# Pacing of the second-half adaLN modulation generator across the per-head GLA loop

A Trainium2 kernel in Tile, reviewed for correctness before it was run.

## The reference

~~~python
import jax, jax.numpy as jnp
from jax import lax
import numpy as np
D_MODEL = 1024
BATCH = 1
SEQ = 1024
DEPTH = 1
GRID_W = 64
CTX_LEN = 256
GLA_HEADS = 4
GLA_DK = D_MODEL // 2
GLA_DV = D_MODEL
GLA_HK = GLA_DK // GLA_HEADS
GLA_HV = GLA_DV // GLA_HEADS
GLA_RANK = 16
GLA_GATE_NORM = 16.0
GLA_CHUNK = 64
CONV_CH = D_MODEL
CONV_K = 3
N_EXPERTS = 16
EC_CAPACITY = 2
D_EXPERT = 2 * D_MODEL
N_MOD = 6
EPS = 1e-6
P_IN = 2 * GLA_DK + 2 * GLA_DV + 2 * GLA_RANK + 3 * CONV_CH + 2 * D_MODEL
kernel_name = "hybrid_gla_shortconv_ecmoe_dit"
def rms_norm(x, g):
    xf = x.astype(jnp.float32)
    y = xf * lax.rsqrt(jnp.mean(xf * xf, axis=-1, keepdims=True) + EPS)
    return (y * g.astype(jnp.float32)).astype(x.dtype)
def adaln(cond, w_ada, b_ada):
    mod = jax.nn.silu(cond) @ w_ada + b_ada
    return [m[:, None, :] for m in jnp.split(mod, N_MOD, axis=-1)]
def modulate(h, shift, scale):
    return h * (1.0 + scale) + shift
def to_heads(t, hd):
    return t.reshape(t.shape[0], t.shape[1], GLA_HEADS, hd).transpose(0, 2, 1, 3)
def project(h, w_in, w_a_up, b_a):
    z = h @ w_in
    offs = np.cumsum([GLA_DK, GLA_DK, GLA_DV, GLA_DV, GLA_RANK, GLA_RANK,
                      CONV_CH, CONV_CH, CONV_CH, D_MODEL])
    q, k, v, g, lr_f, lr_b, u, bg, cg, r_gla, r_conv = jnp.split(z, offs, axis=-1)
    la_f = jax.nn.log_sigmoid(lr_f @ w_a_up[0] + b_a[0]) / GLA_GATE_NORM
    la_b = jax.nn.log_sigmoid(lr_b @ w_a_up[1] + b_a[1]) / GLA_GATE_NORM
    q = to_heads(q * (GLA_HK ** -0.5), GLA_HK)
    return (q, to_heads(k, GLA_HK), to_heads(v, GLA_HV), g,
            to_heads(la_f, GLA_HK), to_heads(la_b, GLA_HK), u, bg, cg, r_gla, r_conv)
def gla_chunked(q, k, v, log_a, s0):
    bsz, h, n, _ = q.shape
    dv = v.shape[-1]
    nc = n // GLA_CHUNK
    rs = lambda t: t.astype(jnp.float32).reshape(bsz, h, nc, GLA_CHUNK, t.shape[-1])
    q, k, v, log_a = rs(q), rs(k), rs(v), rs(log_a)
    b = jnp.cumsum(log_a, axis=-2)
    b_last = b[..., -1:, :]
    q_in = q * jnp.exp(b)
    k_in = k * jnp.exp(-b)
    k_dec = k * jnp.exp(b_last - b)
    mask = jnp.tril(jnp.ones((GLA_CHUNK, GLA_CHUNK), dtype=bool))
    scores = jnp.where(mask, jnp.einsum('bhcld,bhcmd->bhclm', q_in, k_in), 0.0)
    o_intra = jnp.einsum('bhclm,bhcme->bhcle', scores, v)
    u = jnp.einsum('bhcld,bhcle->bhcde', k_dec, v)
    decay = jnp.exp(b_last[..., 0, :])
    def step(s, inp):
        dec_c, u_c = inp
        return dec_c[..., None] * s + u_c, s
    s_fin, s_prev = lax.scan(step, s0.astype(jnp.float32),
                             (jnp.moveaxis(decay, 2, 0), jnp.moveaxis(u, 2, 0)))
    s_prev = jnp.moveaxis(s_prev, 0, 2)
    o = o_intra + jnp.einsum('bhcld,bhcde->bhcle', q_in, s_prev)
    return o.reshape(bsz, h, n, dv), s_fin
def gla_final_state(k, v, log_a):
    k, v, log_a = k.astype(jnp.float32), v.astype(jnp.float32), log_a.astype(jnp.float32)
    b = jnp.cumsum(log_a, axis=2)
    return jnp.einsum('bhnd,bhne->bhde', k * jnp.exp(b[:, :, -1:, :] - b), v)
def centred_conv3(u, w):
    up = jnp.pad(u, [(0, 0)] * (u.ndim - 2) + [(1, 1), (0, 0)])
    return up[..., :-2, :] * w[0] + up[..., 1:-1, :] * w[1] + up[..., 2:, :] * w[2]
def flip_seq(t):
    return jnp.flip(t, axis=2)
def token_mixer(proj, grid_rows, s0_f, s0_b, gla_norm_g, gla_w_o, conv_w, conv_w_out, merge_w_out):
    q, k, v, g, la_f, la_b, u, bg, cg, r_gla, r_conv = proj
    bsz, n, _ = u.shape
    dt = u.dtype
    o_f, s_f = gla_chunked(q, k, v, la_f, s0_f)
    o_b, s_b = gla_chunked(flip_seq(q), flip_seq(k), flip_seq(v), flip_seq(la_b), s0_b)
    o = o_f + flip_seq(o_b)
    o = rms_norm(o, gla_norm_g).transpose(0, 2, 1, 3).reshape(bsz, n, GLA_DV).astype(dt)
    y_gla = (o * jax.nn.silu(g)) @ gla_w_o
    cu = cg * u
    if grid_rows is None:
        conv = centred_conv3(cu, conv_w)
    else:
        conv = centred_conv3(cu.reshape(bsz, grid_rows, GRID_W, CONV_CH), conv_w).reshape(bsz, n, CONV_CH)
    y_conv = (bg * conv) @ conv_w_out
    merged = jax.nn.sigmoid(r_gla) * y_gla + jax.nn.sigmoid(r_conv) * y_conv
    return merged @ merge_w_out, s_f, s_b
def context_states(proj):
    _, k, v, _, la_f, la_b = proj[:6]
    s_f = gla_final_state(k, v, la_f)
    s_b = gla_final_state(flip_seq(k), flip_seq(v), flip_seq(la_b))
    return s_f, s_b
def expert_choice_ffn(h, w_router, w_gate, w_up, w_down):
    bsz, n, d = h.shape
    cap = EC_CAPACITY * n // N_EXPERTS
    aff = jax.nn.softmax((h @ w_router).astype(jnp.float32), axis=-1)
    gates, idx = lax.top_k(jnp.swapaxes(aff, 1, 2), cap)
    xe = jax.vmap(lambda hb, ib: hb[ib])(h, idx)
    hid = jax.nn.silu(jnp.einsum('becd,edf->becf', xe, w_gate)) * jnp.einsum('becd,edf->becf', xe, w_up)
    ye = jnp.einsum('becf,efd->becd', hid, w_down) * gates[..., None].astype(h.dtype)
    return jax.vmap(lambda yb, ib: jnp.zeros((n, d), yb.dtype).at[ib.reshape(-1)].add(yb.reshape(-1, d)))(ye, idx)
def setup_inputs(seed: int = 0) -> dict:
    key = jax.random.key(seed)
    ks = jax.random.split(key, 21)
    D = D_MODEL
    def nrm(k, shape, s):
        return jax.random.normal(k, shape, jnp.float32) * s
    return {
        "x": nrm(ks[0], (BATCH, SEQ, D), 1.0),
        "c": nrm(ks[1], (BATCH, D), 1.0),
        "ctx": nrm(ks[2], (BATCH, CTX_LEN, D), 1.0),
        "c_ctx": nrm(ks[3], (D,), 1.0),
        "w_ada": nrm(ks[4], (DEPTH, D, N_MOD * D), 0.5 * D ** -0.5),
        "b_ada": nrm(ks[5], (DEPTH, N_MOD * D), 0.01),
        "norm1_g": 1.0 + nrm(ks[6], (DEPTH, D), 0.05),
        "norm2_g": 1.0 + nrm(ks[7], (DEPTH, D), 0.05),
        "w_in": nrm(ks[8], (DEPTH, D, P_IN), D ** -0.5),
        "gla_w_a_up": nrm(ks[9], (DEPTH, 2, GLA_RANK, GLA_DK), GLA_RANK ** -0.5),
        "gla_b_a": nrm(ks[10], (DEPTH, 2, GLA_DK), 0.1),
        "gla_norm_g": 1.0 + nrm(ks[11], (DEPTH, GLA_HV), 0.05),
        "gla_w_o": nrm(ks[12], (DEPTH, GLA_DV, D), GLA_DV ** -0.5),
        "conv_w": nrm(ks[13], (DEPTH, CONV_K, CONV_CH), CONV_K ** -0.5),
        "conv_w_out": nrm(ks[14], (DEPTH, CONV_CH, D), CONV_CH ** -0.5),
        "merge_w_out": nrm(ks[15], (DEPTH, D, D), D ** -0.5),
        "router_w": nrm(ks[16], (DEPTH, D, N_EXPERTS), D ** -0.5),
        "exp_w_gate": nrm(ks[17], (DEPTH, N_EXPERTS, D, D_EXPERT), D ** -0.5),
        "exp_w_up": nrm(ks[18], (DEPTH, N_EXPERTS, D, D_EXPERT), D ** -0.5),
        "exp_w_down": nrm(ks[19], (DEPTH, N_EXPERTS, D_EXPERT, D), D_EXPERT ** -0.5),
        "final_g": 1.0 + nrm(ks[20], (D,), 0.05),
    }
def reference(x, c, ctx, c_ctx, w_ada, b_ada, norm1_g, norm2_g, w_in, gla_w_a_up, gla_b_a,
              gla_norm_g, gla_w_o, conv_w, conv_w_out, merge_w_out, router_w,
              exp_w_gate, exp_w_up, exp_w_down, final_g):
    bsz, n, _ = x.shape
    rows = n // GRID_W
    c_ctx_b = jnp.broadcast_to(c_ctx, c.shape)
    for i in range(DEPTH):
        sh1, sc1, gt1, sh2, sc2, gt2 = adaln(c, w_ada[i], b_ada[i])
        csh1, csc1, cgt1, csh2, csc2, cgt2 = adaln(c_ctx_b, w_ada[i], b_ada[i])
        mixer_w = (gla_norm_g[i], gla_w_o[i], conv_w[i], conv_w_out[i], merge_w_out[i])
        hc = modulate(rms_norm(ctx, norm1_g[i]), csh1, csc1)
        pc = project(hc, w_in[i], gla_w_a_up[i], gla_b_a[i])
        if i < DEPTH - 1:
            zero_state = jnp.zeros((bsz, GLA_HEADS, GLA_HK, GLA_HV), jnp.float32)
            yc, s_f, s_b = token_mixer(pc, None, zero_state, zero_state, *mixer_w)
        else:
            s_f, s_b = context_states(pc)
        h = modulate(rms_norm(x, norm1_g[i]), sh1, sc1)
        y, _, _ = token_mixer(project(h, w_in[i], gla_w_a_up[i], gla_b_a[i]), rows, s_f, s_b, *mixer_w)
        x = x + gt1 * y
        h = modulate(rms_norm(x, norm2_g[i]), sh2, sc2)
        x = x + gt2 * expert_choice_ffn(h, router_w[i], exp_w_gate[i], exp_w_up[i], exp_w_down[i])
        if i < DEPTH - 1:
            ctx = ctx + cgt1 * yc
            hc = modulate(rms_norm(ctx, norm2_g[i]), csh2, csc2)
            ctx = ctx + cgt2 * expert_choice_ffn(hc, router_w[i], exp_w_gate[i], exp_w_up[i], exp_w_down[i])
    return rms_norm(x, final_g)
_drawn_inputs = setup_inputs
def setup_inputs(seed=0):
    import zlib
    import numpy as np
    out = dict(_drawn_inputs(seed))
    spreads = {}
    factors = {'ctx': 5.584,
     'c_ctx': 8.0,
     'b_ada': 5.036,
     'norm2_g': 4.853,
     'gla_w_a_up': 2.853,
     'gla_b_a': 8.0,
     'gla_norm_g': 8.0}
    for name, (base, spread) in spreads.items():
        noise = np.random.default_rng([zlib.crc32(name.encode()), seed]).standard_normal(out[name].shape)
        drawn = base * np.exp(spread * noise) if base else spread * noise
        out[name] = __import__('jax').numpy.asarray(drawn.astype(out[name].dtype))
    for name, factor in factors.items():
        out[name] = (out[name] * factor).astype(out[name].dtype)
    return out
~~~

## The kernel before

This version produced NaN or inf:

~~~text
NonfiniteError: mod_d_1277 has 512 nan elements, 16.666666666666664%
~~~

Parts that the change does not touch are left out, as marked.

~~~python
from contextlib import ExitStack
import concourse.bass as bass
import concourse.tile as tile
from concourse import mybir
from concourse.masks import make_identity
from concourse._compat import with_exitstack
F32 = mybir.dt.float32
F32R = mybir.dt.float32r
I32 = mybir.dt.int32
U32 = mybir.dt.uint32
U8 = mybir.dt.uint8
BF16 = mybir.dt.bfloat16
AF = mybir.ActivationFunctionType
OP = mybir.AluOpType
AX = mybir.AxisListType
D = 1024
N = 1024
NCTX = 256
KT = 8
H = 4
DK = 128
DV = 256
C = 128
NCH = N // C
NE = 16
CAP = 128
DE = 2048
EPS = 1e-6
O_Q, O_K, O_V, O_G, O_LR, O_U, O_BG, O_CG, O_RG, O_RC = 0, 512, 1024, 2048, 3072, 3104, 4128, 5152, 6176, 7200
@with_exitstack
def block_kernel(ctx: ExitStack, tc, x, c, cx, c_ctx, w_ada, b_ada, norm1_g, norm2_g, w_in, w_a_up, b_a,
# ... lines 32 to 34 left out
    V, S, G, T = nc.vector, nc.scalar, nc.gpsimd, nc.tensor
# ... lines 36 to 39 left out
    def open_pool(name, side="left", bufs=1):
        cm = tc.tile_pool(name=name, bufs=bufs, side=side, reuse_waits="tile")
# ... lines 42 to 44 left out
    dram = ctx.enter_context(tc.tile_pool(name="dram", bufs=1, space=bass.MemoryType.DRAM))
    psum = ctx.enter_context(tc.tile_pool(name="psum", bufs=8, space=bass.MemoryType.PSUM))
    const = ctx.enter_context(tc.tile_pool(name="const", bufs=1))
    const.tile([128, 40], F32, name="pad")
    top = ctx.enter_context(tc.tile_pool(name="top", bufs=1, side="right"))
    top.tile([128, 56], F32, name="pad")
    small = ctx.enter_context(tc.tile_pool(name="small", bufs=2))
    xpool = ctx.enter_context(tc.tile_pool(name="xp", bufs=8))
    wp, wts = open_pool("wts")
    nx = [0]
    def X(name, dt=F32R):
        i = nx[0] % 8
        nx[0] += 1
        return xpool.tile([128, 2048], dt, name=name, tag="X" if i > 1 else "X2", bufs=6 if i > 1 else 2)
    def ps(name="ps"):
        return psum.tile([128, 512], F32, name=name, tag="ps")
# ... lines 61 to 106 left out
    WRAW, WHL = 3, 3
    def w_load(u):
        src, nk, cols, scale = u
        raw = wts.tile([128, 1024], F32, name="wraw", tag="wraw", bufs=WRAW)
        nc.sync.dma_start(raw.rearrange("p (k c) -> p k c", k=nk), src.rearrange("(k p) c -> p k c", p=128))
        return raw
    def w_halve(u, raw):
# ... lines 114 to 117 left out
        hi = wts.tile([128, 1024], F32R, name="whi", tag="whi", bufs=WHL)
        lo = wts.tile([128, 1024], F32R, name="wlo", tag="wlo", bufs=WHL)
# ... lines 120 to 151 left out
    BASE = len(units)
# ... lines 153 to 162 left out
    mhalf = const.tile([128, 8], F32, name="mhalf")
    V.memset(mhalf, -0.5)
    def rstd_of(dst, ssq, n, cols, eng=None):
        a = small.tile([128, cols], F32, name="rs_a", tag="rs_a", bufs=4)
        r = small.tile([128, cols], F32, name="rs_r", tag="rs_r", bufs=4)
        t = small.tile([128, cols], F32, name="rs_t", tag="rs_t", bufs=4)
# ... lines 169 to 175 left out
    ident = const.tile([128, 128], F32, name="ident")
    make_identity(nc, ident)
    ones = const.tile([128, 128], F32, name="ones")
    V.memset(ones, 1.0)
    jm = small.tile([128, 2, 128], I32, name="jm", bufs=1)
    G.iota(jm, pattern=[[0, 2], [1, 128]], base=0, channel_multiplier=-1)
    maskf = const.tile([128, 256], U8, name="maskf")
    maskb = const.tile([128, 256], U8, name="maskb")
    V.tensor_scalar(maskf, jm.rearrange("p a b -> p (a b)"), 0, None, op0=OP.is_ge)
    V.tensor_scalar(maskb, jm.rearrange("p a b -> p (a b)"), 0, None, op0=OP.is_le)
    vrow = small.tile([128, 128], F32, name="vrow", bufs=1)
    V.memset(vrow, 0.0)
    r0 = 0
    VO = {}
# ... lines 190 to 202 left out
    vec = const.tile([128, 128], F32, name="vec")
# ... lines 204 to 206 left out
    cS = const.tile([128, 2, KT], F32, name="cS")
    sg_ = small.tile([128, 2 * KT], F32, name="sg_")
# ... lines 209 to 213 left out
    gpool.tile([128, 56], F32, name="pad")
    hp, gw = open_pool("gw", "right")
    hpool = gw
    GB = 15
    def g4(name, dt=F32):
        return gw.tile([128, N], dt, name=name, tag="g4", bufs=GB)
    def g2(name, dt=F32):
        return gw.tile([128, 512], dt, name=name, tag="g2", bufs=5)
# ... lines 222 to 227 left out
    def norm_rows(xs):
        for xt in xs:
            sq = gw.tile([128, D], BF16, name="sq", tag="g2", bufs=5)
            ssq = small.tile([128, 1], F32, name="ssq_h", tag="ssq_h")
            S.activation(sq, xt, AF.Square, accum_out=ssq)
            rs = small.tile([128, 1], F32, name="rs_h", tag="rs_h")
# ... lines 234 to 248 left out
    y_d = dram.tile([8, 128, N], F32, name="y_d")
# ... lines 250 to 260 left out
    lrraw = hpool.tile([128, KT, 32], F32, name="lrraw")
# ... lines 262 to 270 left out
    smask = gpool.tile([128, N + 1], BF16, name="smask")
    G.memset(smask, 1.0)
    G.memset(smask[:, 0:N + 1:C], 0.0)
    AFZ = [gpool.tile([128, 256], F32, name=f"az{d}") for d in range(2)]
    for d in range(2):
        G.memset(AFZ[d], 0.0)
    mod = const.tile([128, 16, 2], F32, name="mod")
    G1 = const.tile([128, KT, 2], F32, name="G1")
    cS32 = hpool.tile([128, KT, 32], F32, name="cS32")
    G.memset(cS32, 0.0)
    V.tensor_copy(cS32[:, :, 0:2], cS.rearrange("p a k -> p k a"))
    def ada_mm(j):
# ... lines 283 to 286 left out
        a = hpool.tile([128, 256], F32, name="ada", tag="A", bufs=2)
        V.tensor_copy(a, p[:, :256])
        return a
    def ada_cols(j, a):
# ... lines 291 to 293 left out
        t = small.tile([128, 2, 2], F32, name="adat", tag="adat")
# ... lines 295 to 321 left out
    wa = gpool.tile([96, 2, 512], F32R, name="wa")
# ... lines 323 to 369 left out
    def after(e):
        o1 = small.tile([128, 1], F32, name="o1", tag="o1")
# ... lines 372 to 378 left out
    lrc = hpool.tile([96, NCTX], F32R, name="lrc")
    SCX = gpool.tile([128, 2, H, DV], F32, name="SCX")
# ... lines 381 to 383 left out
    def ctx_decay():
# ... lines 385 to 406 left out
        for d in range(2):
            last = NCTX - 1 if d == 0 else 0
            bl = small.tile([128, H], F32, name="bl", tag="bl")
# ... lines 410 to 466 left out
    lrx = gpool.tile([96, N], F32R, name="lrx")
# ... lines 468 to 482 left out
        S.copy(vt[t2 // 2][:, (t2 % 2) * 512:(t2 % 2 + 1) * 512], p)
    wv = get_m()
    vt = [xl[0], None]
    value_block(wv, vt, 0)
    drain(lh, 3)
    drain(cd, 1)
    value_block(wv, vt, 1)
    drain(lh)
    low_rank(lambda k: hs(k, 512, 1024), 512, lrx[:, 512:1024])
    drain(cd)
    og_d = dram.tile([8, 128, N], F32, name="og_d")
    sig_d = dram.tile([2, 8, 128, N], F32, name="sig_d")
    MID, LAST = (C // 2 - 1, C // 2), (C - 1, 0)
    def head_decay(h, E, RC, S0):
        am, pp = [], []
        for d in range(2):
            a, m = g4("ld_a"), g4("ld_m")
            for f in range(2):
                p = ps()
                decay_mm(lrx[:, f * 512:(f + 1) * 512], d, h, p)
                decay_in(a[:, f * 512:(f + 1) * 512], m[:, f * 512:(f + 1) * 512], p, d, h)
            am.append((a, m))
        for d in range(2):
            S.activation(am[d][0], am[d][0], AF.Exp, scale=-1.0)
        o1 = after(am[1][0])
        yield
        for d in range(2):
            a, m = am[d]
            S.activation(a, a, AF.Ln, bias=o1)
            V.tensor_sub(m, m, a)
            scan(a, m, smask[:, d:N + d], d)
            b3 = a.rearrange("p (c s) -> p c s", s=C)
            mid, last = b3[:, :, MID[d]], b3[:, :, LAST[d]]
            m3 = m.rearrange("p (c s) -> p c s", s=C)
            r = small.tile([128, NCH + 1], F32, name="rc", tag=f"rc{d}")
            V.tensor_sub(r[:, :NCH], last, mid)
            if d == 0:
                V.tensor_add(r[:, 0:NCH - 1], r[:, 0:NCH - 1], mid[:, 1:NCH])
                V.tensor_copy(r[:, NCH:], mid[:, 0:1])
            else:
                V.tensor_add(r[:, 1:NCH], r[:, 1:NCH], mid[:, 0:NCH - 1])
                V.tensor_copy(r[:, NCH:], mid[:, NCH - 1:NCH])
            V.tensor_tensor(m3, b3, mid[:, :, None].to_broadcast([128, NCH, C]), op=OP.subtract)
            RC.append(r)
            yield
        for d in range(2):
            a, m = am[d]
            r = RC[d]
            S.activation(r, r, AF.Exp, scale=1.0 / 16)
            S.activation(a, m, AF.Exp, scale=1.0 / 16)
            S.activation(m, m, AF.Exp, scale=-1.0 / 16)
            E.append((a, m))
        yield
    def head_start(h, RC, S0):
        for d in range(2):
            r = RC[d]
            s0 = gw.tile([128, DV], F32, name="s0", tag="sf" if d == 0 else "s0b", bufs=4 if d == 0 else 1)
            V.tensor_scalar(s0, SCX[:, d, h, :], r[:, NCH:], None, op0=OP.mult)
            S0.append(s0)
    def head_core(h, E, RC, S0, vtile, o, ssq):
        qin, kin = [E[0][0], E[1][0]], [E[0][1], E[1][1]]
        def decay_keys(d):
            kd = g4("kd")
            c0 = 0 if d == 0 else 1
            kd3, ki3 = kd.rearrange("p (c s) -> p c s", s=C), kin[d].rearrange("p (c s) -> p c s", s=C)
            V.tensor_tensor(kd3[:, c0:c0 + NCH - 1], ki3[:, c0:c0 + NCH - 1],
                            RC[d][:, c0:c0 + NCH - 1, None].to_broadcast([128, NCH - 1, C]), op=OP.mult)
            return kd
        def to_tokens(kd, kt, lo_, hi_):
            p = ps()
            for c_ in range(lo_, hi_):
                T.transpose(p[:, (c_ % 4) * 128:(c_ % 4 + 1) * 128], kd[:, c_ * 128:(c_ + 1) * 128], ident)
            S.copy(kt[:, lo_ * 128:hi_ * 128], p[:, (lo_ % 4) * 128:(lo_ % 4 + hi_ - lo_) * 128])
        def outer(kt, c_, p):
            T.matmul(p, kt[:, c_ * 128:(c_ + 1) * 128], vtile(c_), start=True, stop=True)
        def update(d, c_, p, s_in, s_out):
            V.scalar_tensor_tensor(s_out, s_in, RC[d][:, c_:c_ + 1], p, op0=OP.mult, op1=OP.add)
        kdb = decay_keys(1)
        yield
        ktb = g4("kt")
        to_tokens(kdb, ktb, 4, 8)
        to_tokens(kdb, ktb, 1, 4)
        kdf = decay_keys(0)
        yield
        sb_ = [g4("sb0"), g4("sb1")]
        SB = [sb_[c_ // 4][:, (c_ % 4) * 256:(c_ % 4 + 1) * 256] for c_ in range(NCH - 1)] + [S0[1]]
        for g in ((7, 6), (5, 4), (3, 2), (1,)):
            p = ps()
            for i, c_ in enumerate(g):
                outer(ktb, c_, p[:, i * 256:(i + 1) * 256])
            for i, c_ in enumerate(g):
                update(1, c_, p[:, i * 256:(i + 1) * 256], SB[c_], SB[c_ - 1])
            if g[0] == 5:
                yield
        ktf = g4("kt")
        to_tokens(kdf, ktf, 0, 4)
        to_tokens(kdf, ktf, 4, 7)
        yield
        SF = [S0[0]]
        def scores(j2):
            pa = ps()
            for d in range(2):
                for j in range(2):
                    c_ = 2 * j2 + j
                    T.matmul(pa[:, (2 * d + j) * 128:(2 * d + j + 1) * 128], kin[d][:, c_ * 128:(c_ + 1) * 128],
                             qin[d][:, c_ * 128:(c_ + 1) * 128], start=True, stop=True)
            for d in range(2):
                V.copy_predicated(AFZ[d], maskf if d == 0 else maskb, pa[:, d * 256:(d + 1) * 256])
            A = gw.tile([128, 256], F32, name="A", tag="A", bufs=2)
            V.tensor_add(A, AFZ[0], AFZ[1])
            return A
        def forward(j2):
            p = ps()
            cs = [c_ for c_ in (2 * j2, 2 * j2 + 1) if c_ < NCH - 1]
            for i, c_ in enumerate(cs):
                outer(ktf, c_, p[:, i * 256:(i + 1) * 256])
            for i, c_ in enumerate(cs):
                sn = gw.tile([128, DV], F32, name="sf", tag="sf", bufs=4)
                update(0, c_, p[:, i * 256:(i + 1) * 256], SF[c_], sn)
                SF.append(sn)
        A = scores(0)
        yield
        forward(0)
        for j2 in range(4):
            An = scores(j2 + 1) if j2 < 3 else None
            yield
            p = ps()
            for j in range(2):
                c_ = 2 * j2 + j
                pp = p[:, j * 256:(j + 1) * 256]
                T.matmul(pp, A[:, j * 128:(j + 1) * 128], vtile(c_), start=True, stop=False)
                T.matmul(pp, qin[0][:, c_ * 128:(c_ + 1) * 128], SF[c_], start=False, stop=False)
                T.matmul(pp, qin[1][:, c_ * 128:(c_ + 1) * 128], SB[c_], start=False, stop=True)
            oo = o[j2 // 2][:, (j2 % 2) * 512:(j2 % 2 + 1) * 512]
            S.copy(oo, p)
            for j in range(2):
                sq = gw.tile([128, DV], BF16, name="sqo", tag="sqo", bufs=1)
                S.activation(sq, oo[:, j * 256:(j + 1) * 256], AF.Square, accum_out=ssq[:, 2 * j2 + j:2 * j2 + j + 1])
            if j2 < 3:
                forward(j2 + 1)
            A = An
        yield
    def gate_block(which, j, f, w):
        p = ps()
        for i, _ in enumerate(products(p, [(w(k), hs(k, f * 512, (f + 1) * 512)) for k in range(KT)], 0, True, True)):
            if i == 11:
                yield
        sgm = g2("sgm")
        S.activation(sgm, p, AF.Sigmoid)
        nc.gpsimd.dma_start(sig_d[which, j, :, f * 512:(f + 1) * 512], sgm)
        yield
    def gates(h):
        for j in range(4):
            w = ws.get()
            for f in range(2):
                yield from gate_block(0 if h < 2 else 1, 4 * (h % 2) + j, f, w)
    def og_store(h, o, f):
        for j in range(2):
            p = ps()
            for t in range(4):
                T.transpose(p[:, t * 128:(t + 1) * 128], o[f][:, t * 256 + j * 128:t * 256 + (j + 1) * 128], ident)
            st = g2("ogs")
            S.copy(st, p)
            nc.gpsimd.dma_start(og_d[2 * h + j, :, f * 512:(f + 1) * 512], st)
    mod_d = dram.tile([4, D], F32, name="mod_d")
    def later_modulation():
        n = 0
        for i in range(8):
            acc = g2("acc")
            c0 = 2 * D + i * 512
            for k in range(KT):
                raw = g2("raw2")
                nc.sync.dma_start(raw, w_ada[k * 128:(k + 1) * 128, c0:c0 + 512])
                yield
                if k == 0:
                    V.tensor_scalar(acc, raw, cS[:, 0, 0:1], None, op0=OP.mult)
                else:
                    V.scalar_tensor_tensor(acc, raw, cS[:, 0, k:k + 1], acc, op0=OP.mult, op1=OP.add)
            brow = g2("brow")[0:1]
            nc.sync.dma_start(brow, b_ada[:, c0:c0 + 512])
            yield
            p = ps()
            T.matmul(p[0:1, :], ones[:, 0:1], acc, start=True, stop=True)
            V.tensor_tensor(brow, p[0:1, :], brow, op=OP.add)
            nc.gpsimd.dma_start(mod_d[i // 2:i // 2 + 1, (i % 2) * 512:(i % 2 + 1) * 512], brow)
    lm = later_modulation()
    late = []
    for h in range(H):
        E, RC, S0 = [], [], []
        hd = head_decay(h, E, RC, S0)
        if h:
            drain(hd, 1)
            wv = get_m()
            vt = [g4("v0"), None]
        for t2 in range(0 if h else 2, 4):
            if t2 == 2:
                vt[1] = g4("v1")
            value_block(wv, vt, t2)
            drain(hd, 1)
            if t2 == 0 and late:
                late.pop()()
        drain(hd)
        vtile = lambda t: vt[t // 4][:, (t % 4) * 256:(t % 4 + 1) * 256]
        for b in range(2):
            wqk = ws.get()
            for f in range(2):
                p = ps()
                for i, _ in enumerate(products(p, [(wqk(k), hs(k, f * 512, (f + 1) * 512)) for k in range(KT)], 0, True, True)):
                    if h == 0 and b == 1 and i % 6 == 5:
                        drain(cs_, 1)
                for d in range(2):
                    e = E[d][b][:, f * 512:(f + 1) * 512]
                    if b == 0:
                        V.scalar_tensor_tensor(e, p, DK ** -0.5, e, op0=OP.mult, op1=OP.mult)
                    else:
                        V.tensor_tensor(e, p, e, op=OP.mult)
        if h == 0:
            drain(cs_)
        head_start(h, RC, S0)
        o = [g4("o0"), g4("o1")]
        ssq = small.tile([128, NCH], F32, name="ssq_o", tag="ssq_o")
        core = head_core(h, E, RC, S0, vtile, o, ssq)
        gt = gates(h)
        drain(core, 1)
        while not drain(gt, 1):
            drain(core, 1)
            drain(lm, 1)
        drain(core)
        rs = small.tile([128, NCH], F32, name="rs_o", tag="rs_o")
        rstd_of(rs, ssq, DV, NCH)
        def scale_store(f, h=h, o=o, rs=rs):
            for t in range(4 * f, 4 * f + 4):
                os_ = o[f][:, (t % 4) * 256:(t % 4 + 1) * 256]
                V.tensor_scalar(os_, os_, rs[:, t:t + 1], None, op0=OP.mult)
            og_store(h, o, f)
        late.append(lambda f_=scale_store: (f_(0), f_(1)))
    pu0 = {}
    for i in range(2):
        w = ws.get()
        for f in range(2):
            pu0[i, f] = p = ps()
            mmw(p, [(w(k), hs(k, f * 512, (f + 1) * 512)) for k in range(KT)])
        if late:
            late.pop()()
    close(hp)
    close(gp)
    yp, ypool = open_pool("yp", "right")
    cp, cpool = open_pool("cp", "right")
    def Y(name):
        return ypool.tile([128, 2048], F32R, name=name, tag="Y", bufs=8)
    def t2_(name):
        return cpool.tile([128, 512], F32, name=name, tag="t2", bufs=14)
    cv_d = dram.tile([8, 128, N], F32, name="cv_d")
    og2_d = dram.tile([8, 128, N], F32, name="og2_d")
    TT = {n: (Y(f"t{n}h"), Y(f"t{n}l")) for n in (1, 2, 3)}
    def tokens_split():
        y = {}
        for k in range(4):
            for r, c_ in ((0, 1), (0, 0), (1, 1), (1, 0)):
                y[k, r, c_] = t = t2_("yq")
                nc.sync.dma_start(t, y_d[4 * r + k, :, c_ * 512:(c_ + 1) * 512])
            def cut(n, t, k=k):
                if n == 4:
                    hi, lo = hs(k, 512, 1024)
                else:
                    hi, lo = (a[:, k * 512:(k + 1) * 512] for a in TT[n])
                split(hi, lo, t)
            t1, t2, t3, t4 = y[k, 0, 0], y[k, 1, 1], y[k, 0, 1], y[k, 1, 0]
            V.tensor_sub(t1, t3, t1)
            V.tensor_sub(t3, t2, t3)
            V.tensor_sub(t2, t2, t1)
            cut(1, t1)
            cut(2, t2)
            V.tensor_sub(t4, t4, t2)
            yield
            y[k] = (cut, t3, t4)
        for k in range(4):
            c_, t3, t4 = y[k]
            c_(3, t3)
            c_(4, t4)
            yield
    def part(hi, lo, o=0):
        return lambda k: (hi[:, o + k * 128:o + (k + 1) * 128], lo[:, o + k * 128:o + (k + 1) * 128])
    def whole(*raw):
        hi = wts.tile([128, 1024], F32R, name="whi", tag="whi", bufs=WHL)
        lo = wts.tile([128, 1024], F32R, name="wlo", tag="wlo", bufs=WHL)
        w_ = 1024 // len(raw)
        for i, r in enumerate(raw):
            split(hi[:, i * w_:(i + 1) * w_], lo[:, i * w_:(i + 1) * w_], r)
        return part(hi, lo), part(hi, lo, 512)
    raws = {}
    def pair_load(n):
        if n < len(PAIRS) and n not in raws:
            b_, jp = PAIRS[n]
            raws[n] = [w_load((w_in[:, b_ + j * 128:b_ + (j + 1) * 128], 8, 128, None)) for j in (2 * jp, 2 * jp + 1)]
    def weights_side(n, A):
        if n >= len(PAIRS):
            return
        a, b = raws[n]
        A[1, 1], A[1, 2] = whole(a)
        yield
        s_ = cpool.tile([128, 1024], F32, name="s12", tag="s12", bufs=1)
        V.tensor_tensor(s_[:, :512], b[:, :512], b[:, 512:], op=OP.add)
        V.tensor_sub(s_[:, 512:], s_[:, :512], a[:, :512])
        A["s1"], A["s2"] = whole(s_)
        yield
        V.tensor_sub(b[:, :512], a[:, :512], b[:, :512])
        V.tensor_sub(a[:, 512:], a[:, 512:], s_[:, 512:])
        A["s3"], A["s4"] = whole(b[:, :512], a[:, 512:])
        yield
        w3 = cpool.tile([128, 2, 512], F32R, name="w3", tag="w3", bufs=1)
        split(w3[:, 0], w3[:, 1], b[:, 512:])
        A[2, 2] = part(w3[:, 0], w3[:, 1])
        pair_load(n + 1)
        yield
    def tk(n):
        if n in TT:
            hi, lo = TT[n]
            return lambda k: (hi[:, k * 512:(k + 1) * 512], lo[:, k * 512:(k + 1) * 512])
        r, c_ = n
        return lambda k: hs(4 * r + k, c_ * 512, (c_ + 1) * 512)
    def pair(n, finish, t_first=False):
        A, A_next = ops[n], ops.setdefault(n + 1, {})
        nxt_ = weights_side(n + 1, A_next)
        def prod(p, a, b, first=True):
            mmw(p, [(A[a](k), tk(b)(k)) for k in range(4)], 0, first, True, not first)
            for f in behind[:]:
                f()
            behind.clear()
        def snap(p, name="snap"):
            t = t2_(name)
            S.copy(t, p)
            return t
        def later(f):
            behind.append(f)
        def step():
            later(lambda: drain(nxt_, 1))
        t = {}
        def keep(n_, p):
            later(lambda: t.update({n_: snap(p)}))
        b1, b2, b3 = ps(), ps(), ps()
        if not t_first:
            prod(b1, (1, 1), (0, 0))
            keep("p1", b1)
            prod(b2, (1, 2), (1, 0))
            step()
            later(lambda: finish(0, 0, b2, t["p1"]))
            prod(b1, "s2", 2, False)
            keep("u2", b1)
            prod(b3, "s1", 1)
            keep("p5", b3)
            step()
            prod(b1, "s3", 3, False)
            keep("u3", b1)
            prod(b3, "s4", (1, 1), False)
            step()
            later(lambda: finish(1, 1, t["u3"], t["p5"]))
            later(lambda: finish(0, 1, b3, t["u2"]))
            prod(b1, (2, 2), (0, 1), False)
            step()
            later(lambda: finish(1, 0, b1, None))
            return
        prod(b1, "s2", 2)
        keep("p6", b1)
        prod(b3, "s1", 1)
        keep("p5", b3)
        prod(b1, "s3", 3, False)
        prod(b2, (1, 1), (0, 0))
        keep("p1", b2)
        prod(b2, (1, 2), (1, 0), False)
        def sums():
            V.tensor_tensor(t["p5"], t["p5"], t["p1"], op=OP.add)
            V.tensor_tensor(t["p6"], t["p6"], t["p1"], op=OP.add)
            V.tensor_tensor(t["p5"], b1, t["p5"], op=OP.add)
        later(sums)
        later(lambda: finish(0, 0, b2, None))
        prod(b3, "s4", (1, 1), False)
        later(lambda: finish(1, 1, t["p5"], None))
        later(lambda: finish(0, 1, b3, t["p6"]))
        prod(b1, (2, 2), (0, 1), False)
        later(lambda: finish(1, 0, b1, t["p1"]))
    behind = []
    PAIRS = [(b_, jp) for jp in range(4) for b_ in (O_U, O_CG, O_BG)][1:] + [(O_G, jp) for jp in range(4)]
    ops = {0: {}}
    pair_load(0)
    us = {}
    order = tc.manual_schedule(engines={mybir.EngineType.PE, mybir.EngineType.Activation, mybir.EngineType.DVE})
    order.__enter__()
    ts = tokens_split()
    w0 = weights_side(0, ops[0])
    drain(ts, 4)
    drain(w0, 1)
    for (i, f), p in pu0.items():
        us[i, f] = t2_("u")
        S.copy(us[i, f], p)
        drain(ts, 1)
        if i or f:
            drain(w0, 1)
    def fin_u(jp):
        def finish(i, f, p, s_):
            if s_ is None:
                s_ = t2_("u")
                S.copy(s_, p)
            else:
                V.tensor_tensor(s_, p, s_, op=OP.add)
            us[i, f] = s_
        return finish
    def times(p, s_, o):
        if s_ is not None:
            V.tensor_tensor(s_, p, s_, op=OP.add)
            p = s_
        V.tensor_tensor(o, p, o, op=OP.mult)
    def fin_cg(jp):
        def finish(i, f, p, s_):
            j, u = 2 * jp + i, us[i, f]
            times(p, s_, u)
            cvt = t2_("cv")
            S.activation(cvt, u, AF.Copy, scale=vcol("conv", 8 + j))
            u3, c3 = u.rearrange("p (r w) -> p r w", w=64), cvt.rearrange("p (r w) -> p r w", w=64)
            V.scalar_tensor_tensor(c3[:, :, 1:], u3[:, :, :63], vcol("conv", j), c3[:, :, 1:], op0=OP.mult, op1=OP.add)
            V.scalar_tensor_tensor(c3[:, :, :63], u3[:, :, 1:], vcol("conv", 16 + j), c3[:, :, :63], op0=OP.mult, op1=OP.add)
            us[i, f] = cvt
        return finish
    def fin_bg(jp):
        def finish(i, f, p, s_):
            times(p, s_, us[i, f])
            nc.gpsimd.dma_start(cv_d[2 * jp + i, :, f * 512:(f + 1) * 512], us[i, f])
        return finish
    def fin_g(jp):
        ot = {}
        for i, f in ((0, 0), (1, 1), (0, 1), (1, 0)):
            ot[i, f] = t2_("ot")
            nc.gpsimd.dma_start(ot[i, f], og_d[2 * jp + i, :, f * 512:(f + 1) * 512])
        def finish(i, f, p, s_):
            if s_ is not None:
                V.tensor_tensor(s_, p, s_, op=OP.add)
                p = s_
            sg = s_ if s_ is not None else t2_("sgg")
# ... lines 921 to 948 left out
    P_d = dram.tile([8, 128, N], F32, name="P_d")
# ... lines 950 to 974 left out
    gt1 = cpool.tile([128, D], F32, name="gt1", tag="s12", bufs=1)
# ... lines 976 to 980 left out
    MW = {}
    def merge_weights(nb):
        for kk in range(2):
            hi, lo = X("mwh"), X("mwl")
            MW[nb, kk] = (hi, lo)
            for q in range(2):
                raw = wts.tile([128, 2, 512], F32, name="wraw", tag="wraw", bufs=WRAW)
# ... lines 988 to 1014 left out
    RING = ER1 + 8 + 1 + 2
    er1, er1p = open_pool("er1")
    eunits = []
    DOWN = ((0, 0), (0, 1), (0, 2), (1, 0), (1, 1), (1, 2), (0, 3), (1, 3))
# ... lines 1019 to 1026 left out
    def ring():
# ... lines 1028 to 1030 left out
        if i < ER1:
            return er1p.tile([128, 2048], F32, name="eraw", tag="eraw", bufs=ER1)
        if i == RING - 1:
            return er2p.tile([128, 2048], F32, name="eraw3", tag="eraw3", bufs=1)
        if ER1 + 4 <= i < ER1 + 6:
            return xpool.tile([128, 2048], F32, name="eraw4", tag="X2", bufs=2)
        return ypool.tile([128, 2048], F32, name="eraw2", tag="Y", bufs=8)
# ... lines 1038 to 1045 left out
    def e_halve(u, raw):
        hi, lo = (xpool.tile([128, 2048], F32R, name=n, tag="X", bufs=6) for n in ("ewh", "ewl"))
# ... lines 1048 to 1059 left out
    SIDE = (7, 13)
    def side():
        return sp.tile([128, 2048], F32, name="side", tag="side", bufs=2)
# ... lines 1063 to 1067 left out
    rp.tile([128, 56], F32, name="pad")
    spc, sp = open_pool("sp", "right")
    mp, mpool = open_pool("mp", "right")
    jr = mpool.tile([128, 128], I32, name="jr", tag="sq2", bufs=1)
    G.iota(jr, pattern=[[1, 128]], base=0, channel_multiplier=-1)
    oneb = rp.tile([128, 128], BF16, name="oneb")
    V.memset(oneb, 1.0)
    trib = rp.tile([128, 128], BF16, name="trib")
    V.tensor_scalar(trib, jr, 0, -1.0, op0=OP.is_le, op1=OP.mult)
    seg = mpool.tile([128, 256], BF16, name="seg")
    V.memset(seg, 1.0)
    V.memset(seg[:, 0:256:8], 0.0)
    iot = mpool.tile([128, 128], I32, name="iot", tag="sq2", bufs=1)
    G.iota(iot, pattern=[[1, 128]], base=1, channel_multiplier=0)
    slots = rp.tile([128, 128], F32, name="slots")
    V.tensor_copy(slots, iot)
    pay = rp.tile([128, NE, 8, 5], BF16, name="pay")
    iop = mpool.tile([128, 2, NE, 8], I32, name="iop", tag="sq2", bufs=1)
# ... lines 1086 to 1089 left out
    x1_d = dram.tile([N, D], F32, name="x1_d")
    h2_d = dram.tile([N, D], F32, name="h2_d")
    mrow = mpool.tile([32, 128], F32, name="mrow", tag="x1T", bufs=1)
    nc.gpsimd.dma_start(mrow[0:24], mod_d[1:4, :].rearrange("a (r q) -> (a r) q", q=128))
    nc.gpsimd.dma_start(mrow[24:32], final_g.rearrange("(r q) -> r q", q=128))
    wr = mpool.tile([128, KT, NE], F32, name="wr")
    nc.gpsimd.dma_start(wr, router_w.rearrange("(k p) e -> p k e", p=128))
    xh = [None] * 8
    def x_load(*ts):
# ... lines 1099 to 1103 left out
        else:
            xh[ts[0]] = mpool.tile([128, D], F32, name="x1", tag="x1", bufs=1)
# ... lines 1106 to 1108 left out
    wr2 = mpool.tile([128, KT, 32], F32, name="wr2")
    G.memset(wr2, 0.0)
    br = rp.tile([128, NE], F32, name="br")
    AF_ = rp.tile([128, NE, 8], F32, name="aff")
    GROUPS = ((0, 1), (2, 3), (4, 5), (6,), (7,))
    afp = [mpool.tile([128, 32 * len(g)], F32, name=f"afp{i}") for i, g in enumerate(GROUPS)]
    for a in afp:
        G.memset(a, 0.0)
    mc = rp.tile([128, 32], F32, name="mc")
    g2c = rp.tile([128, KT], F32, name="g2c")
    def router_weights():
# ... lines 1120 to 1124 left out
        shb = mpool.tile([128, KT, 128], F32, name="shb", tag="h2", bufs=2)
# ... lines 1126 to 1134 left out
    def finish_tile(t, xt):
        nc.gpsimd.dma_start(x1_d[t * 128:(t + 1) * 128, :], xt)
        sq = mpool.tile([128, D], BF16, name="sq2", tag="sq2", bufs=1)
        ssq = small.tile([128, 1], F32, name="ssq2", tag="ssq2")
        S.activation(sq, xt, AF.Square, accum_out=ssq)
        rs = small.tile([128, 1], F32, name="rs2", tag="rs2", bufs=4)
# ... lines 1141 to 1143 left out
        xT = mpool.tile([128, D], F32, name="x1T", tag="x1T", bufs=1)
# ... lines 1145 to 1151 left out
        h2 = mpool.tile([128, D], F32, name="h2", tag="h2", bufs=2)
# ... lines 1153 to 1159 left out
        la = mpool.tile([128, 128], F32, name="la", tag="la", bufs=2)
# ... lines 1161 to 1164 left out
        lg = small.tile([128, NE], F32, name="lg", tag="lg")
        V.tensor_reduce(lg, pl[:, :128].rearrange("p (g c) -> p c g", g=4)[:, :NE], axis=AX.X, op=OP.add)
        V.scalar_tensor_tensor(lg, lg, rs, br, op0=OP.mult, op1=OP.add)
        mx = small.tile([128, 1], F32, name="mx", tag="mx")
        V.tensor_reduce(mx, lg, axis=AX.X, op=OP.max, negate=True)
        sm = small.tile([128, 1], F32, name="sm", tag="sm")
# ... lines 1171 to 1181 left out
    def cleaned(v, h, tag, end=None):
        n, w = v.shape
        while h:
            o = mpool.tile([n, w], F32, name="bt", tag=(tag if h > 1 else end) or tag, bufs=2)
# ... lines 1186 to 1191 left out
    def merged(a, b, tag, end=None):
        n, w = a.shape
        m = min(2 * w, CAP)
        o = mpool.tile([n, m], F32, name="bt", tag=tag, bufs=2)
# ... lines 1196 to 1200 left out
    def group_sorted(i):
        w = afp[i].shape[1]
        a = mpool.tile([128, w], F32, name="sa", tag="sa", bufs=1)
        V.transpose(a, afp[i])
        v = mpool.tile([128, w], F32, name="sv", tag="sv", bufs=1)
# ... lines 1206 to 1211 left out
        for n in (64, 32):
            b = mpool.tile([n, v.shape[1]], F32, name="sb", tag="sb", bufs=1)
# ... lines 1214 to 1228 left out
    one_t = rp.tile([128, 1], F32, name="one_t")
# ... lines 1230 to 1273 left out
    tmin = mpool.tile([NE, CAP], F32, name="tmin")
    V.tensor_tensor(tmin, su["all"][:NE], su[len(GROUPS) - 1][:NE, ::-1], op=OP.max)
    tcol = mpool.tile([NE, 1], F32, name="tcol")
# ... lines 1277 to 1280 left out
    sel = mpool.tile([128, 2, NE, 8], BF16, name="sel")
    cum = mpool.tile([128, 2, NE, 8], BF16, name="cum")
# ... lines 1283 to 1291 left out
    slot = rp.tile([128, NE, 8], F32, name="slot")
    sl2 = mpool.tile([128, 128], F32, name="sl2")
# ... lines 1294 to 1310 left out
    def gather(e):
        oh = ep.tile([128, 8, CAP], BF16, name="oh", tag="oh", bufs=1)
# ... lines 1313 to 1319 left out
        ig = small.tile([128, 2], F32, name="ig", tag="ig", bufs=3)
        V.tensor_reduce(ig[:, 0:1], p[:, 0:2], axis=AX.X, op=OP.add)
        V.tensor_reduce(ig[:, 1:2], p[:, 2:5], axis=AX.X, op=OP.add)
        idc = small.tile([128, 1], U32, name="idc", tag="idc", bufs=3)
        V.tensor_copy(idc, ig[:, 0:1])
        xe = ep.tile([128, D], F32, name="xe", tag="xe", bufs=1)
# ... lines 1326 to 1329 left out
    def expert_in(e, n=4):
        xe = tok[e][1]
        for g in range(0, KT, n):
# ... lines 1333 to 1336 left out
            if g == 0:
                hi = ep.tile([128, D], F32R, name="xeh", tag="xeh", bufs=1)
                lo = ep.tile([128, D], F32R, name="xel", tag="xel", bufs=1)
            y = ep.tile([128, 512], F32, name="xey", tag="sge", bufs=2)
# ... lines 1341 to 1347 left out
    one_g = rp.tile([128, 1], F32, name="one_g")
# ... lines 1349 to 1359 left out
    gt2 = ep.tile([128, D], F32, name="gt2")
    def spread(dst, c0):
        for n in range(2):
            dg = ep.tile([128, 4, 128], F32, name="dg", tag="oh", bufs=1)
# ... lines 1364 to 1374 left out
    NB = 24
# ... lines 1376 to 1380 left out
    def hidden(e, nb, st):
        sg = ep.tile([128, 512], F32, name="sge", tag="sge", bufs=2)
# ... lines 1383 to 1390 left out
        if nb % 2 == 0:
            st["hd"] = sp.tile([128, 2, 2, 512], F32R, name="hd", tag="side", bufs=2)
# ... lines 1393 to 1396 left out
    def expert_out(e, st):
        idc, gate = tok[e][0], tok[e][2]
        ye = ep.tile([128, D], F32, name="ye", tag="xe", bufs=1)
# ... lines 1400 to 1404 left out
        if e == NE - 2:
            lt["xl"] = xl = ep.tile([128, D], F32, name="xl", tag="xe", bufs=1)
# ... lines 1407 to 1410 left out
    ssq = small.tile([128, 8], F32, name="ssq3", bufs=1)
    ssl = small.tile([128, 2], F32, name="ssl", bufs=1)
    rs = small.tile([128, 8], F32, name="rs3", bufs=1)
# ... lines 1414 to 1423 left out
    def row_sum(t):
        sq = ep.tile([128, D], BF16, name="sq3", tag="oh", bufs=1)
# ... lines 1426 to 1431 left out
    def last_rows(n2, st):
        gate, xl, zl, fg = tok[NE - 1][2], lt["xl"], lt["zl"], lt["fg"]
        h = slice(n2 * 512, (n2 + 1) * 512)
        yl = ep.tile([128, 512], F32, name="yl", tag="sge", bufs=2)
        sq = ep.tile([128, 512], F32, name="sq4", tag="sge", bufs=2)
# ... lines 1437 to 1440 left out
    L = (NE - 1) * NB
# ... lines 1442 to 1479 left out
    rl = small.tile([128, 1], F32, name="rl", bufs=1)
# ... lines 1481 to 1493 left out
_INS = ["x", "c", "ctx", "c_ctx", "w_ada", "b_ada", "norm1_g", "norm2_g", "w_in", "gla_w_a_up", "gla_b_a",
        "gla_norm_g", "gla_w_o", "conv_w", "conv_w_out", "merge_w_out", "router_w",
        "exp_w_gate", "exp_w_up", "exp_w_down", "final_g"]
def kernel(**inputs):
# ... lines 1498 to 1502 left out
    for name in _INS:
        a = _np.ascontiguousarray(inputs[name])
        arrays[f"in_{name}_dram"] = a
        args.append(nc.dram_tensor(f"in_{name}_dram", a.shape, mybir.dt.from_np(a.dtype), kind="ExternalInput").ap())
    o = nc.dram_tensor("out_0_dram", (1, N, D), F32, kind="ExternalOutput").ap()
# ... lines 1508 to 1512 left out
~~~

## The change

The gt1, sh2, sc2 and gt2 modulation vectors are computed by the generator `later_modulation`, which streams `w_ada` in 512-column blocks through small SBUF tiles and stores each finished block to `mod_d`. Its steps are spread through the per-head loop, so the weight loads and Vector work fill gaps in the GLA and gate phases. The change adds one step after each value block for heads 1 to 3, and runs the generator to its end after the head loop. All eight blocks of `mod_d` are then issued before the `gw` pool closes and before the merge, router and expert phases read them.

~~~diff
--- before.py
+++ after.py
@@ -680,8 +680,10 @@
             value_block(wv, vt, t2)
             drain(hd, 1)
             if t2 == 0 and late:
                 late.pop()()
+            if h:
+                drain(lm, 1)
         drain(hd)
         vtile = lambda t: vt[t // 4][:, (t % 4) * 256:(t % 4 + 1) * 256]
         for b in range(2):
             wqk = ws.get()
@@ -715,8 +717,9 @@
                 os_ = o[f][:, (t % 4) * 256:(t % 4 + 1) * 256]
                 V.tensor_scalar(os_, os_, rs[:, t:t + 1], None, op0=OP.mult)
             og_store(h, o, f)
         late.append(lambda f_=scale_store: (f_(0), f_(1)))
+    drain(lm)
     pu0 = {}
     for i in range(2):
         w = ws.get()
         for f in range(2):
~~~

## The check

The check is the build for the chip, then a run in the instruction-level simulator with its race detector on. The run must end, and the outputs must be finite and agree with the reference within bounds. The ways it can end:

A. it passes
B. a data race: two accesses to the same memory (SBUF, PSUM or DRAM) that nothing orders, a PSUM bank conflict among them
C. a semaphore race: a wait that different increments can meet, or an increment or clear that is not ordered with a wait and can change what the wait sees
D. deadlock or hang: instructions wait on each other for ever, whether the build finds the cycle, the simulator stops, or the run times out
E. NaN or inf turns up in an output or on the way
F. wrong values: finite, but they differ from the reference by more than the check allows
G. a read of memory that was never written or still holds another tile's data, or an access out of bounds
H. the build refuses the kernel: no space, an operand or instruction that the hardware rules do not allow, or a check of the builder such as low-precision accumulation
I. the chip stops the program with an error

## The review, before the run

**Step count, the reason for the earlier NaN.** Each block `i` of `later_modulation` yields eight times in the `k` loop and once after the `brow` load, so nine yields. The block's final matmul, add and store run on the step after its ninth yield. Eight blocks therefore need 72 yields plus one more resume, or 73 steps.

Before the change the only steps came from `while not drain(gt, 1)`. `gates(h)` gives 4 j × 2 f × 2 yields = 16 false returns per head, so 64 steps over four heads. Step 64 stores block 6 and starts block 7. Block 7, 512 columns of row 3, is never stored. `mod_d[1:4]` has 3072 elements and 512 of them are 16.67%, which matches the message exactly.

**Step count after.** Heads 1 to 3 each run `t2` over four values and `if h: drain(lm, 1)` adds 12 steps. The total is 76, at least 73, so the generator ends during head 3's gate loop, at its 13th step. `drain(lm)` after the loop completes it whatever the pacing. Draining an exhausted generator already happens with `drain(hd)`, which follows five single steps on a generator of four yields.

**Ordering of `mod_d`.** The eight writes cover `[i // 2, (i % 2) * 512 : +512]`, hence all of `[4, D]`. The visible reader, the `mrow` load from `mod_d[1:4]`, comes later in program order, and the DRAM tile is tracked. Columns start at `2 * D`, so the rows are gt1, sh2, sc2, gt2, in line with the reference split.

**Slots of tag `g2` (5 buffers).** The users in this loop once the generator has started are `acc`, `raw2`, `brow`, `sgm` and `ogs`.
- Whenever the generator is suspended it holds at most `acc` plus one of `raw2` or `brow`. Three slots remain for `sgm` and `ogs`, each freed by its own store.
- The old code also suspended the generator across `late.pop()()`, with four `ogs` tiles passing through, so that state is not new.
- On resume the Vector engine consumes the raw tile before the next load needs a slot. The next block's `acc` is first written after its first raw tile, and the previous `acc` ends at the ones-matmul. Every wait points to earlier code, so no cycle appears.

**PSUM.** The generator takes one bank, writes it with a single `start=True, stop=True` matmul and reads it at once. The new step follows a finished value block. No `ps()` tile is held across it by a suspended gate block, because `gt` is exhausted before the next head starts.

**Pool lifetime.** `drain(lm)` runs before `close(hp)`, so `gw` tiles are still legal. No tile shape, tag or pool size changes, so space is unchanged.

**Uninitialised reads.** `brow` uses only partition 0, which is loaded in full. `acc` is written whole at `k == 0`, then accumulated in place. `ones` and `cS` are set before the loop.

**Manual schedule.** `tc.manual_schedule` is entered after this region, so the added steps do not alter its fixed engine order.

**Numerics.** The sums are the same fp32 products in the same order. Only the issue time moves. The Strassen–Winograd phase checks out on paper. T4 is stored negated as `t4 - t2`, and `prod(b1, (2, 2), (0, 1), False)` adds it, as the sign requires.

**Least trusted place.** It is what runs after the `mod_d` load: router, top-k selection, expert gather and the final norm. The earlier run stopped at that read, so its result says nothing about them, and much of that code is not shown. The changed lines do not touch them. A second risk is a different schedule of the `g2` ring against the weight loads on the sync queue, and the count above finds no cycle there.

Chances: A 86%, B 1%, C 1%, D 3%, E 2%, F 4%, G 1%, H 1%, I 1%.

Forecast: A.

## The result

The version gave wrong values.

~~~text
output 0 (1, 1024, 1024): relative error 4.791e-01 (under 2e-2 is asked for); farthest at (0, 781, 524): -5.991354465484619 for 6.2108869552612305
~~~

## The repair

A later version passed the same check. Against the failing version:

~~~diff
--- before.py
+++ after.py
@@ -786,23 +786,23 @@
         yield
         s_ = cpool.tile([128, 1024], F32, name="s12", tag="s12", bufs=1)
         V.tensor_tensor(s_[:, :512], b[:, :512], b[:, 512:], op=OP.add)
         V.tensor_sub(s_[:, 512:], s_[:, :512], a[:, :512])
         A["s1"], A["s2"] = whole(s_)
         yield
         V.tensor_sub(b[:, :512], a[:, :512], b[:, :512])
         V.tensor_sub(a[:, 512:], a[:, 512:], s_[:, 512:])
         A["s3"], A["s4"] = whole(b[:, :512], a[:, 512:])
+        pair_load(n + 1)
         yield
         w3 = cpool.tile([128, 2, 512], F32R, name="w3", tag="w3", bufs=1)
         split(w3[:, 0], w3[:, 1], b[:, 512:])
         A[2, 2] = part(w3[:, 0], w3[:, 1])
-        pair_load(n + 1)
         yield
     def tk(n):
         if n in TT:
             hi, lo = TT[n]
             return lambda k: (hi[:, k * 512:(k + 1) * 512], lo[:, k * 512:(k + 1) * 512])
         r, c_ = n
         return lambda k: hs(4 * r + k, c_ * 512, (c_ + 1) * 512)
     def pair(n, finish, t_first=False):
         A, A_next = ops[n], ops.setdefault(n + 1, {})
@@ -846,28 +846,28 @@
             later(lambda: finish(1, 0, b1, None))
             return
         prod(b1, "s2", 2)
         keep("p6", b1)
         prod(b3, "s1", 1)
         keep("p5", b3)
         prod(b1, "s3", 3, False)
         prod(b2, (1, 1), (0, 0))
         keep("p1", b2)
-        prod(b2, (1, 2), (1, 0), False)
+        prod(b3, "s4", (1, 1), False)
         def sums():
             V.tensor_tensor(t["p5"], t["p5"], t["p1"], op=OP.add)
             V.tensor_tensor(t["p6"], t["p6"], t["p1"], op=OP.add)
             V.tensor_tensor(t["p5"], b1, t["p5"], op=OP.add)
         later(sums)
+        later(lambda: finish(1, 1, t["p5"], None))
+        prod(b2, (1, 2), (1, 0), False)
+        later(lambda: finish(0, 1, b3, t["p6"]))
         later(lambda: finish(0, 0, b2, None))
-        prod(b3, "s4", (1, 1), False)
-        later(lambda: finish(1, 1, t["p5"], None))
-        later(lambda: finish(0, 1, b3, t["p6"]))
         prod(b1, (2, 2), (0, 1), False)
         later(lambda: finish(1, 0, b1, t["p1"]))
     behind = []
     PAIRS = [(b_, jp) for jp in range(4) for b_ in (O_U, O_CG, O_BG)][1:] + [(O_G, jp) for jp in range(4)]
     ops = {0: {}}
     pair_load(0)
     us = {}
     order = tc.manual_schedule(engines={mybir.EngineType.PE, mybir.EngineType.Activation, mybir.EngineType.DVE})
     order.__enter__()
~~~

## Which parts matter

Each of these was run through the same check:

- only the part of the repair at lines 795 to 795 (from `yield`) of the failing version: gave wrong values, as before
- only the part of the repair at lines 855 to 855 (from `prod(b2, (1, 2), (1, 0), False)`) of the failing version: gave wrong values ("output 0 (1, 1024, 1024): relative error 5.731e-01 (under 2e-2 is asked for); farthest at (0, 787, 368): 2.624443531036377 for -7.945011138916016")
- only the part of the repair at lines 861 to 864 (from `later(lambda: finish(0, 0, b2, None))`) of the failing version: gave wrong values, as before
- the repair without its part at lines 799 to 799 (from `pair_load(n + 1)`) of the failing version: passed the check
- the repair without its part at lines 855 to 855 (from `prod(b2, (1, 2), (1, 0), False)`) of the failing version: gave wrong values, as before
- the repair without its part at lines 861 to 864 (from `later(lambda: finish(0, 0, b2, None))`) of the failing version: gave wrong values ("output 0 (1, 1024, 1024): relative error 5.731e-01 (under 2e-2 is asked for); farthest at (0, 787, 368): 2.624443531036377 for -7.945011138916016")

## Why

**The fault is a deferred copy of a PSUM bank that the very next product adds to.** It lies in the `t_first` branch of `pair`, which the change does not touch. The change did cure the earlier NaN in `mod_d`: the run now ends with finite values, and this older fault shows.

`prod` emits its matmuls first and only then runs the closures in `behind`. `keep(n_, p)` appends such a closure, so the copy made by `snap` is emitted after the matmuls of the *next* `prod`. That is right only if the next product writes another bank. In the failing branch the order is:

1. `prod(b2, (1, 1), (0, 0))` leaves P1 in `b2`.
2. `keep("p1", b2)` only queues the copy.
3. `prod(b2, (1, 2), (1, 0), False)` adds P2 to `b2`, then runs the queued copy.

So `t["p1"]` holds P1 + P2. `sums` adds it to `t["p5"]` and `t["p6"]`, and the last line of the branch passes it to `finish(1, 0, b1, t["p1"])`. Three of the four output quadrants, (1, 1), (0, 1) and (1, 0), carry an extra P2. Only (0, 0), read from `b2` itself, is right. P2 is the product over half of the contraction, so the error is as large as a partial result, and every value stays finite. Nothing is unordered: the copy faithfully reads what the traced order put there.

Every other `keep` is followed by a product into another bank. In the branch without `t_first`, `keep("p1", b1)` is followed by a product into `b2`.

**The repair.** Line 855 becomes `prod(b3, "s4", (1, 1), False)`, so the P1 copy runs while `b2` still holds P1. Lines 861 to 864 move the P2 product, and `finish(0, 0, b2, None)`, the one call that needs it, after that. `sums` still reads `b1` before its last product. This cures the arithmetic.

The two parts are halves of one swap, and the runs show that both are needed:

- **Only line 855:** the P3 product runs twice and the P2 product never. (0, 0) lacks P2 and (0, 1) has P3 twice. The run gave 5.731e-01.
- **Only lines 861 to 864:** P2 is added twice and P3 never, and the copy is still spoiled. The run gave wrong values.

**The move of `pair_load(n + 1)` has nothing to do with the fault.** Adding it at line 795 alone still gave wrong values. The repair with line 799 kept passed, since `n not in raws` makes a second call do nothing. Line 855 alone and the repair without lines 861 to 864 differ only in this move and print the same error. The smallest repair, the swap without any move, was not run.

**Not settled.** The calls that pass `t_first=True` are left out, so how many pairs are hit is not shown. The branch does run, since edits inside it change the result. The figure 4.791e-01 and the place (0, 781, 524) cannot be derived, because later matmuls and expert selection mix the error.

## On a chip

Yes, a chip would give wrong numbers without an error, because the copy is correctly ordered behind the matmuls that add P2. This rests on the code and on the Trainium skill's page "PSUM — Partial Sum Buffer": a matmul without `first_mm` adds where the written bit is set, and a synchronised read in the middle of an accumulation group is allowed and returns the sum so far. No run on a chip is shown.

## The review in hindsight

The step that went wrong is "The Strassen–Winograd phase checks out on paper." The sentence on the sign of T4 that follows it is right, but the review checked the algebra and did not follow where each `keep` is emitted. `prod` runs `behind` after its own `mmw`, so each capture has to be read one product later. Listing the bank of each product in the `t_first` branch gives b1, b3, b1, b2, b2, b3, b1. The one repeated neighbour is `b2`, with `keep("p1", b2)` between the two. All of these lines are shown.

The PSUM paragraph looked only at the generator's bank and the gate blocks, not at `b1`, `b2` and `b3`, which are read and added to in turn.

The least trusted place was set at the code after the `mod_d` load, on the ground that the earlier run stopped there. A stop for NaN says nothing about whether earlier finite values are right, so the pair phase was just as unproven.

The count of steps for the modulation generator was right: 73 needed, 64 before, and the NaN is gone.

## What to carry to other kernels

Where work is queued to be emitted behind the next operation, read each queued capture at the point where it is emitted, and list what is written to its buffer in between. With PSUM accumulators, check that no product into the same bank comes between a queued copy and its emission, in every branch of the helper. When a change cures a NaN, treat all finite values before and after it as unchecked: a stop for non-finite data compares nothing with the reference.
